# A change to a kernel

A Trainium2 kernel in Tile for eight cores. Each change is traced through the code before it is run; then its result is given, and at the end why.

## The inputs

From the reference program:

~~~python
D_MODEL = 1024
BATCH = 1
SEQ = 1024
DEPTH = 1
ATT_HEADS = 8
ATT_HEAD_DIM = D_MODEL // ATT_HEADS // 2
ATT_V_DIM = 2 * ATT_HEAD_DIM
ATT_WIDTH = ATT_HEADS * ATT_V_DIM
Q_BLOCK = 128
SSM_WIDTH = D_MODEL // 2
SSM_GROUP = 16
SSM_GROUPS = SSM_WIDTH // SSM_GROUP
SSM_STATE = 64
DT_MIN = 1e-3
DT_MAX = 1e-1
N_BRANCHES = 2
SPLIT_SIZES = [ATT_WIDTH] * 4 + [SSM_WIDTH] * 2 + [D_MODEL] * N_BRANCHES
IN_WIDTH = sum(SPLIT_SIZES)
EPS = 1e-5
kernel_name = 'hybrid_diffattn_s5_gated_block'
_first_inputs = setup_float32
_narrow_inputs = setup_float32
~~~

The reference program's inputs, by name, type and shape, before any split over the cores:

~~~text
x: bfloat16 [1, 1024, 1024]
norm_g: bfloat16 [1, 1024]
w_in: bfloat16 [1, 1024, 7168]
lambda_q1: bfloat16 [1, 64]
lambda_k1: bfloat16 [1, 64]
lambda_q2: bfloat16 [1, 64]
lambda_k2: bfloat16 [1, 64]
subln_g: bfloat16 [1, 128]
w_o_att: bfloat16 [1, 1024, 1024]
ssm_lambda_re: bfloat16 [1, 32, 64]
ssm_lambda_im: bfloat16 [1, 32, 64]
ssm_log_dt: bfloat16 [1, 32]
ssm_b_re: bfloat16 [1, 32, 64, 16]
ssm_b_im: bfloat16 [1, 32, 64, 16]
ssm_c_re: bfloat16 [1, 32, 16, 64]
ssm_c_im: bfloat16 [1, 32, 16, 64]
ssm_d: bfloat16 [1, 32, 16]
w_glu: bfloat16 [1, 512, 512]
b_glu: bfloat16 [1, 512]
w_o_ssm: bfloat16 [1, 512, 1024]
w_out: bfloat16 [1, 1024, 1024]
final_g: bfloat16 [1024]
~~~

## The kernel

This version passes the check below. Parts that the changes do not touch are left out, as marked.

~~~python
import functools
import math
import numpy as np
import concourse.bass as bass
from concourse import mybir
from concourse.kernels.custom_comms.operand import DstId, remote_transfer
from concourse.libnrt import PhysicalAddress, get_dma_mask_from_physical, logical_to_physical_core_id
BF = mybir.dt.bfloat16
F32 = mybir.dt.float32
HF = mybir.dt.float16
I32 = mybir.dt.int32
OP = mybir.AluOpType
AF = mybir.ActivationFunctionType
AX = mybir.AxisListType
CORES = [list(range(8))]
P = 128
EPS = 1e-5
RG = ("core_a", "core_b", "hbm")
MAGIC = 12582912.0
# ... lines 20 to 32 left out
def routes(lg, node):
    first = lg - lg % 8
    cores = [logical_to_physical_core_id(first + r, node, trn_type="TRN2") for r in range(8)]
    me = cores[lg % 8]
    allowed = [get_dma_mask_from_physical(me, d) for d in cores]
    taken, pair = 0, [0] * 8
    for r in sorted(range(8), key=lambda r: bin(allowed[r]).count("1")):
        free = [e for e in range(16) if (allowed[r] & ~taken) >> e & 1][:2]
# ... lines 41 to 43 left out
    for d in cores:
        pa = PhysicalAddress.from_phys(d)
        ids.append(DstId(rid=pa.rid, pnc=pa.pnc))
    return lg % 8, ids, pair, allowed
def scatter(tc, cc, sem, parts):
    for arm in tc.SwitchCoreId([mybir.EngineType.Pool]):
        rank, ids, pair, _ = routes(arm.logical, arm.node_id_4)
        tr = []
        for r in range(8):
            src, dst = parts(rank, r)
            tr.append(remote_transfer(dst_ids=[ids[r]], dma_engine_mask=pair[r], remote_sem=sem.sem, src=src, dst=dst))
        cc.remote_dma_fused(tr)
def kernel(tc, ins, outs):
    nc = tc.nc
    out = outs[0]
    V, S, G, T = nc.vector, nc.scalar, nc.gpsimd, nc.tensor
    D = nc.sync
    pid = nc.partition_id()
    slopes = nc.inline_tensor(
        np.array([[2.0 ** -(h + 1)] for h in range(8)], dtype=np.float32), name="alibi_slopes"
    )
    u_dr = nc.dram_tensor("u_chunks", [P, 512], BF)
    y_dr = nc.dram_tensor("y_rows", [1024, 64], BF)
    from contextlib import ExitStack
    with ExitStack() as es:
        cp = es.enter_context(tc.tile_pool(name="const", bufs=1))
        wk = es.enter_context(tc.tile_pool(name="work", bufs=2))
        wk3 = es.enter_context(tc.tile_pool(name="work3", bufs=3))
        sp = es.enter_context(tc.tile_pool(name="ssm", bufs=1))
        E = mybir.EngineType
# ... lines 74 to 79 stand in the diff
        w_in = ins["w_in"][0].rearrange("(t p) n -> p t n", p=P)
        wqk = cp.tile([P, 8, 256], BF, name="wqk", tag="wqk")
        wvz = cp.tile([P, 8, 256], BF, name="wvz")
        wuz = cp.tile([P, 8, 128], BF, name="wuz")
        wg = cp.tile([P, 8, 256], BF, name="wg")
        off128 = pid * 128
        off64 = pid * 64
        def load_w(dst, base, n=128):
            D.dma_start(out=dst, in_=w_in[:, :, bass.ds((off128 if n == 128 else off64) + base, n)])
        lre = cp.tile([P, 2], BF, name="lre")
        lim = cp.tile([P, 2], BF, name="lim")
        ldt = cp.tile([P, 2], BF, name="ldt")
        g8 = cp.tile([8, P], BF, name="g8")
# ... lines 93 to 99 stand in the diff
        S.dma_start(out=g8[:], in_=ins["norm_g"][0].rearrange("(t p) -> t p", p=P))
        for i in range(4):
            D.dma_start(out=xt[:, i, :], in_=x3[:, i, :])
        load_w(wqk[:, :, 0:128], 0)
        load_w(wqk[:, :, 128:256], 1024)
        for i in range(4, 8):
            D.dma_start(out=xt[:, i, :], in_=x3[:, i, :])
        load_w(wuz[:, :, 0:64], 4096, 64)
        load_w(wuz[:, :, 64:128], 4608, 64)
        load_w(wvz[:, :, 0:128], 2048)
        load_w(wvz[:, :, 128:256], 3072)
        bre = cp.tile([P, 2, 16], BF, name="bre")
        bim = cp.tile([P, 2, 16], BF, name="bim")
        cnat = cp.tile([64, 2, 2, 64], BF, name="cnat")
        dcol = cp.tile([16, 4], BF, name="dcol")
        D.dma_start(out=bre[:], in_=ins["ssm_b_re"][0].rearrange("(q g) p h -> (g p) q h", g=2))
        D.dma_start(out=bim[:], in_=ins["ssm_b_im"][0].rearrange("(q g) p h -> (g p) q h", g=2))
        for ri, nm in enumerate(("ssm_c_re", "ssm_c_im")):
            D.dma_start(out=cnat[:, ri, 0, :], in_=ins[nm][0].rearrange("g h p -> (g h) p"))
        D.dma_start(out=dcol[:], in_=ins["ssm_d"][0].rearrange("g h -> h g"), allow_slow_non_contiguous=True)
        sublb = cp.tile([P, 128], BF, name="sublb")
        D.dma_start(out=sublb[:], in_=ins["subln_g"][0].partition_broadcast(P))
        lamv = cp.tile([P, 4, 64], BF, name="lamv")
        for k, nm in enumerate(("lambda_q1", "lambda_k1", "lambda_q2", "lambda_k2")):
            D.dma_start(out=lamv[:, k, :], in_=ins[nm][0].partition_broadcast(P))
        load_w(wg[:, :, 0:128], 5120)
        load_w(wg[:, :, 128:256], 6144)
        bgl = cp.tile([P, 4], BF, name="bgl")
        D.dma_start(out=bgl[:], in_=ins["b_glu"][0].rearrange("(t p) -> p t", p=P), allow_slow_non_contiguous=True)
        w_o = cp.tile([P, 8, 1024], BF, name="w_o")
        w_glu = cp.tile([P, 4, 512], BF, name="w_glu")
        w_os = cp.tile([P, 4, 1024], BF, name="w_os")
        w_out = cp.tile([P, 8, 1024], BF, name="w_out")
        xres = cp.tile([P, 1024], BF, name="xres")
        fgb = cp.tile([P, 1024], BF, name="fgb")
        def load_late():
            D.dma_start(out=w_glu[:], in_=ins["w_glu"][0].rearrange("(t p) n -> p t n", p=P))
            D.dma_start(out=w_os[:], in_=ins["w_o_ssm"][0].rearrange("(t p) n -> p t n", p=P))
            D.dma_start(out=w_o[:], in_=ins["w_o_att"][0].rearrange("(t p) n -> p t n", p=P))
# ... lines 139 to 146 stand in the diff
        wz = cp.tile([P, 512], BF, name="wz")
# ... lines 148 to 164 stand in the diff
        NA = NE + 128
        cnt = st("cnt", [P, NA])
        G.iota(cnt[:, 0:9], pattern=[[1, 9]], base=0, channel_multiplier=0, allow_small_or_imprecise_dtypes=True)
        G.iota(cnt[:, 9:NE], pattern=[[-1, 8]], base=7, channel_multiplier=0, allow_small_or_imprecise_dtypes=True)
        G.iota(cnt[:, NE:NA], pattern=[[8, 128]], base=0, channel_multiplier=0, allow_small_or_imprecise_dtypes=True)
        G.iota(mast[:], pattern=[[1, 1024]], base=-896, channel_multiplier=-1, allow_small_or_imprecise_dtypes=True)
        G.affine_select(out=mast[:], in_=mast[:], compare_op=OP.is_ge, fill=-1e30, base=896, pattern=[[-1, 1024]], channel_multiplier=1)
        lref, limf, ldtf, dt_ = st("lref", [P, 2]), st("limf", [P, 2]), st("ldtf", [P, 2]), st("dt_", [P, 2])
        dre, th0, rr = st("dre", [P, 2]), st("th0", [P, 2]), st("rr", [P, 2])
        V.tensor_copy(idh[:], idf[:])
        V.tensor_copy(idb[:], idf[:])
        V.tensor_copy(ldtf[:], ldt[:])
        G.tensor_tensor(dt_[:], ebase[:], ldtf[:], OP.pow)
        V.tensor_scalar(lref[:], lre[:], -1e-4, None, OP.min)
        V.tensor_copy(limf[:], lim[:])
        V.tensor_tensor(th0[:], limf[:], dt_[:], OP.mult)
        V.tensor_tensor(dre[:], lref[:], dt_[:], OP.mult)
        V.tensor_scalar(th0[:], th0[:], 1.0 / (2.0 * math.pi), None, OP.mult)
        V.tensor_scalar(rr[:], th0[:], MAGIC, None, OP.add)
        V.tensor_scalar(rr[:], rr[:], -MAGIC, None, OP.add)
        V.tensor_tensor(th0[:], th0[:], rr[:], OP.subtract)
        ang, angr, trg = st("ang", [P, 4, NA]), st("angr", [P, 4, NA]), st("trg", [P, 4, NA])
        for q in range(2):
            for sc in range(2):
                V.tensor_scalar(ang[:, sc * 2 + q, :], cnt[:], th0[:, q:q + 1], 0.25 * sc, OP.mult, OP.add)
        xT = cp.tile([P, 8, 1024], HF, name="xT")
        ms = cp.tile([P, 8], F32, name="ms")
        rstd = cp.tile([P, 8], F32, name="rstd")
        gTf = cp.tile([P, 8], F32, name="gTf")
        tps = {}
        def scale_w(w, ts=range(8)):
            wh = w[:].bitcast(HF)
            for t in ts:
                V.tensor_scalar(wh[:, t, :], w[:, t, :], gTf[:, t:t + 1], None, OP.mult)
            return wh
        def scale_w_act(w):
            wh = w[:].bitcast(HF)
            for t in range(8):
                S.activation(wh[:, t, :], w[:, t, :], AF.Copy, scale=gTf[:, t:t + 1])
            return wh
        def square(i):
            junk = wk3.tile([P, 1024], BF, name="junk", tag="scr")
            S.activation(junk[:], xt[:, i, :], AF.Square, scale=1.0 / 32.0, accum_out=ms[:, i:i + 1])
            G.tensor_scalar(ms[:, i:i + 1], ms[:, i:i + 1], EPS, None, OP.add)
            G.tensor_tensor(rstd[:, i:i + 1], ms[:, i:i + 1], nhalf[:, 0:1], OP.pow)
        def flip(i):
            xn = wk3.tile([P, 1024], HF, name="xn")
            V.tensor_scalar(xn[:], xt[:, i, :], rstd[:, i:i + 1], None, OP.mult)
            tps[i] = ps.tile([P, 8, P], HF, name="tp", tag="ps")
            for t in range(8):
                T.transpose(tps[i][:, t, :], xn[:, t * P:(t + 1) * P], idh[:])
        def flipped(i):
            V.tensor_copy(xT[:, :, i * P:(i + 1) * P], tps.pop(i)[:])
        qz = cp.tile([P, 2, 1024], HF, name="qz")
        kT = cp.tile([P, 1024], HF, name="kT")
        us = cp.tile([64, 8, P], BF, name="us")
        zsT = cp.tile([P, 1024], BF, name="zsT")
        def proj(w, cols, h):
            acc = ps.tile([P, 512], F32, name="acc", tag="ps")
            for t in range(8):
                T.matmul(acc[:], lhsT=w[:, t, cols], rhs=xT[:, t, h * 512:h * 512 + 512], start=t == 0, stop=t == 7)
            return acc
        def q_out(acc, h):
            hs = slice(h * 512, h * 512 + 512)
            S.activation(qz[:, 0, hs], acc[:], AF.Copy, scale=m01[:, 0:1])
            V.tensor_scalar(qz[:, 1, hs], acc[:], m01[:, 1:2], None, OP.mult)
        def k_out(acc, h):
            S.copy(kT[:, h * 512:h * 512 + 512], acc[:])
        def uz_out(pu, h):
            hs = slice(h * 512, h * 512 + 512)
            V.tensor_copy(us[:, :, 64 * h:64 * h + 64], pu[0:64, :].rearrange("p (c j) -> p j c", j=8))
            zt = wk3.tile([P, 512], F32, name="zt", tag="scr")
# ... lines 237 to 298 stand in the diff
            pv = ps.tile([P, 256], F32, name="pv", tag="ps")
            for t in range(8):
                T.matmul(pv[:], lhsT=xT[:, t, i * P:(i + 1) * P], rhs=wvz_h[:, t, :], start=t == 0, stop=t == 7)
            V.tensor_copy(v_sb[:, i, :], pv[:, 0:128])
            th = wk.tile([P, 128], F32, name="th")
            S.activation(th[:], pv[:, 128:256], AF.Tanh, scale=0.5)
# ... lines 305 to 311 stand in the diff
        att_r = cp.tile([P, 8, P], BF, name="att_r")
        allo = cp.tile([P, 8, 1024], BF, name="allo", tag="xa")
        cc = es.enter_context(
            tc.collective(replica_groups=CORES, shared_outs=[y_r[:], zs_r[:], sg_r[:], att_r[:], allo[:]], sems=8)
        )
        s0, s1, s2, s3 = cc.sems[0:4]
        attT = cp.tile([P, 8, P], BF, name="attT")
        live = {}
        def scores(i):
            nk = P * (i + 1)
            a = live[i] = {"pr": []}
            mn = wk3.tile([P, 2], F32, name="mn")
            ls = wk3.tile([P, 2], F32, name="ls")
            for c in range(2):
                s_ps = pb.tile([P, 1024], F32, name="s_ps", tag="pb")
                for k0 in range(0, nk, 512):
                    k1 = min(nk, k0 + 512)
                    T.matmul(s_ps[:, k0:k1], lhsT=qz[:, c, i * P:(i + 1) * P], rhs=kT[:, k0:k1], start=True, stop=True)
                s_sb = wk.tile([P, 1024], F32, name="s_sb")
                V.tensor_tensor_reduce(s_sb[:, 0:nk], s_ps[:, 0:nk], mast[:, 1024 - nk:1024], -1.0, 3.0e38, OP.add, OP.min, mn[:, c:c + 1])
# ... lines 332 to 337 stand in the diff
            V.tensor_scalar(rl[:, 3:4], rl[:, 0:1], 1.0 / math.sqrt(128.0), None, OP.mult)
            a["dg"] = wk3.tile([P, P], BF, name="dg")
            G.tensor_scalar(a["dg"][:], idf[:], rl[:, 2:3], nlam[:, 0:1], OP.mult, OP.mult)
        def probs(i):
            a = live[i]
            a["pT"] = wk.tile([P, 8, P], BF, name="pT")
            for k0 in range(0, i + 1, 4):
                k1 = min(i + 1, k0 + 4)
                pp = ps.tile([P, 4, P], F32, name="pp", tag="ps")
                for kt in range(k0, k1):
                    T.matmul(pp[:, kt - k0, :], lhsT=a["pr"][0][:, kt * P:(kt + 1) * P], rhs=idh[:], start=True, stop=False)
                    T.matmul(pp[:, kt - k0, :], lhsT=a["pr"][1][:, kt * P:(kt + 1) * P], rhs=a["dg"][:], start=False, stop=True)
                if k0 == 0:
                    V.tensor_copy(a["pT"][:, k0:k1, :], pp[:, 0:k1 - k0, :])
                else:
                    S.copy(a["pT"][:, k0:k1, :], pp[:, 0:k1 - k0, :])
        def values(i):
            a = live[i]
            po = ps.tile([P, P], F32, name="po", tag="ps")
            for kt in range(i + 1):
                T.matmul(po[:], lhsT=a["pT"][:, kt, :], rhs=v_sb[:, kt, :], start=kt == 0, stop=kt == i)
            oj = wk.tile([P, P], F32, name="oj")
            oms = wk3.tile([P, 2], F32, name="oms")
            S.activation(oj[:], po[:], AF.Square, scale=a["rl"][:, 3:4], accum_out=oms[:, 0:1])
            G.tensor_scalar(oms[:, 0:1], oms[:, 0:1], EPS, None, OP.add)
# ... lines 363 to 370 stand in the diff
            V.tensor_copy(attT[:, i, :], tp2[:])
        sg = cp.tile([P, 8, 2, P], HF, name="sg")
        def gate(k):
# ... lines 374 to 401 stand in the diff
        G.tensor_tensor(t2[:], lb, i3, OP.mult)
        G.tensor_tensor(t1[:], t1[:], t2[:], OP.add)
        G.tensor_tensor(cr[:], t1[:], den[:], OP.mult)
        G.tensor_tensor(t1[:], lb, l3, OP.mult)
        G.tensor_tensor(t2[:], nre[:], i3, OP.mult)
        G.tensor_tensor(t1[:], t1[:], t2[:], OP.subtract)
        G.tensor_tensor(ci[:], t1[:], den[:], OP.mult)
        bbr, bbi, u1, u2 = (st(n, [P, 2, 16]) for n in ("bbr", "bbi", "u1", "u2"))
        crb, cib = cr[:].to_broadcast([P, 2, 16]), ci[:].to_broadcast([P, 2, 16])
        G.tensor_tensor(u1[:], bre[:], crb, OP.mult)
        G.tensor_tensor(u2[:], bim[:], cib, OP.mult)
        G.tensor_tensor(bbr[:], u1[:], u2[:], OP.subtract)
# ... lines 414 to 424 stand in the diff
            G.tensor_scalar(bb[:, g2:4:2, 1, :], bbi[:], msk[:, g2, 0:1], None, OP.mult)
        for ri in range(2):
            G.tensor_copy(cnat[:, ri, 1, :], cnat[:, ri, 0, :])
        ct = st("ct", [P, 2, 2, 16])
        def c_flip():
            for ri in range(2):
                pc = ps.tile([P, 64], BF, name="pc", tag="ps")
                T.transpose(pc[:], cnat[:, ri, :, :], idb[0:64, 0:64])
# ... lines 433 to 442 stand in the diff
        w1, w2 = st("w1", [P, 2, 9, 16]), st("w2", [P, 2, 9, 16])
        def powers(t, a, n):
            return t[:, :, a:a + n].unsqueeze(3).to_broadcast([P, 2, n, 16])
        def spread(ap, n):
            return ap.unsqueeze(2).to_broadcast([P, 2, n, 16])
        for ri, (a, b, op) in enumerate(((bbr, bbi, OP.subtract), (bbi, bbr, OP.add))):
# ... lines 449 to 454 stand in the diff
            G.tensor_tensor(h2[:], powers(li, 0, 9), spread(ct[:, :, b, :], 9), OP.mult)
# ... lines 456 to 538 stand in the diff
            T.matmul(py[:, g, :], lhsT=ut[:, g, :], rhs=toep[:, g, :], start=True, stop=False)
            for ri, sst in enumerate((ssr, ssi)):
# ... lines 541 to 600 stand in the diff
            for n in range(4):
# ... lines 602 to 618 stand in the diff
            hs = slice(512 * h, 512 * h + 512)
            for t in range(8):
                T.matmul(po2[:, hs], lhsT=mT[:, t, :], rhs=w_out[:, t, hs], start=t == 0, stop=t == 7)
# ... lines 622 to 634 stand in the diff
            rank, ids, _, allowed = routes(arm.logical, arm.node_id_4)
            total = sum(bin(routes(arm.logical - rank + r, arm.node_id_4)[3][0]).count("1") for r in range(8))
            for k in range(NP):
                cc.remote_dma_fused(
                    [remote_transfer(dst_ids=[ids[0]], dma_engine_mask=allowed[0], remote_sem=cc.sems[4 + k].sem, src=ob[rows[k], :], dst=allo[rows[k], rank, :])]
                )
            if rank == 0:
                for k in range(NP):
                    cc.wait_inc(cc.sems[4 + k], total, acquire=[allo[rows[k]]])
        o3 = out[0].rearrange("(r p) d -> p r d", p=P)
        for k in range(NP):
            with tc.If(pid == 0):
                D.dma_start(out=o3[rows[k]], in_=allo[rows[k]])
~~~

## The check

Each version is built for the chip and then run in the instruction-level simulator with its race detector on. The run must end, and the outputs must be finite and agree with the reference within bounds. A version can fail by a data race, a semaphore race, a deadlock, NaN or inf, wrong values, a read of memory that it has not written, or a refusal by the build. The simulator fills memory that was never written with NaN and refuses most reads of bytes that still belong to an earlier tile. Tile gives a tile its slot at its first write; tiles of one tag take their slots in the order in which the code first writes them, while other ready work may be reordered; a deadlock over slots is found when the kernel is built.

## Change 1, to the kernel above

~~~diff
--- before.py
+++ after.py
@@ -74,6 +74,11 @@
         pb = es.enter_context(tc.tile_pool(name="psb", bufs=2, space=bass.MemoryType.PSUM))
         ps = es.enter_context(tc.tile_pool(name="pss", bufs=4, space=bass.MemoryType.PSUM))
         st = lambda nm, shp, dt=F32, tag=None: sp.tile(shp, dt, name=nm, tag=tag or nm)
+        order = tc.manual_schedule(engines={E.PE, E.DVE, E.Activation, E.Pool})
+        order.__enter__()
+        nhalf = cp.tile([P, 8], F32, name="nhalf")
+        V.memset(nhalf[:], -0.5)
+        S.activation(nhalf[:, 4:5], nhalf[:, 0:1], AF.Sin)
         x2 = ins["x"][0]
         xt = cp.tile([P, 8, 1024], BF, name="xt", tag="xa")
         x3 = x2.rearrange("(i p) d -> p i d", p=P)
@@ -93,7 +98,7 @@
         slope = cp.tile([P, 1], F32, name="slope")
         ldt_src = ins["ssm_log_dt"][0].rearrange("(q g) -> g q", g=2)
         for g2 in range(2):
-            S.dma_start(out=ldt[64 * g2:64 * g2 + 64, :], in_=ldt_src[g2].partition_broadcast(64), allow_slow_non_contiguous=True)
+            G.dma_start(out=ldt[64 * g2:64 * g2 + 64, :], in_=ldt_src[g2].partition_broadcast(64), allow_slow_non_contiguous=True)
         S.dma_start(out=lre[:], in_=ins["ssm_lambda_re"][0].rearrange("(q g) p -> (g p) q", g=2), allow_slow_non_contiguous=True)
         S.dma_start(out=lim[:], in_=ins["ssm_lambda_im"][0].rearrange("(q g) p -> (g p) q", g=2), allow_slow_non_contiguous=True)
         S.dma_start(out=slope[:], in_=slopes[bass.ds(pid, 1), :].squeeze(0).partition_broadcast(P))
@@ -139,8 +144,6 @@
             D.dma_start(out=w_out[:], in_=ins["w_out"][0].rearrange("(t p) n -> p t n", p=P))
             D.dma_start(out=xres[:], in_=x2[bass.ds(off128, 128), :])
             D.dma_start(out=fgb[:], in_=ins["final_g"][:].partition_broadcast(P))
-        order = tc.manual_schedule(engines={E.PE, E.DVE, E.Activation, E.Pool})
-        order.__enter__()
         idf = cp.tile([P, P], F32, name="idf")
         idb = cp.tile([P, P], BF, name="idb")
         idh = cp.tile([P, P], HF, name="idh")
@@ -148,17 +151,14 @@
         V.memset(wz[:], 0.0)
         V.memset(idf[:], 1.0)
         G.affine_select(out=idf[:], in_=idf[:], compare_op=OP.is_equal, fill=0.0, base=0, pattern=[[-1, P]], channel_multiplier=1)
-        nhalf = cp.tile([P, 8], F32, name="nhalf")
-        V.memset(nhalf[:], -0.5)
         m01 = cp.tile([P, 2], F32, name="m01")
         V.memset(m01[:], 0.0)
         V.memset(m01[0:64, 0:1], 0.125)
         V.memset(m01[64:128, 1:2], 0.125)
         ebase = cp.tile([P, 2], F32, name="ebase")
         V.memset(ebase[:], math.e)
-        S.activation(nhalf[:, 4:5], nhalf[:, 0:1], AF.Sin)
         warm = ps.tile([P, 512], F32, name="warm", tag="ps")
-        for k in range(14):
+        for k in range(16):
             T.matmul(warm[:], lhsT=wz[:, 0:128], rhs=wz[:], start=True, stop=True)
         mast = cp.tile([P, 1024], F32, name="mast")
         NE = 17
@@ -237,62 +237,6 @@
             S.activation(zt[64:128, :], pu[64:128, :], AF.Tanh, scale=0.5)
             V.scalar_tensor_tensor(zsT[64:128, hs], zt[64:128, :], 1.0, pu[64:128, :], OP.add, OP.mult)
         QC, KC, AC = slice(0, 128), slice(128, 256), slice(0, 128)
-        square(0)
-        square(1)
-        flip(0)
-        V.tensor_scalar(angr[:], ang[:], MAGIC, None, OP.add)
-        flip(1)
-        gps = ps.tile([P, 8], BF, name="gps", tag="ps")
-        T.transpose(gps[:], g8[:], idb[0:8, 0:8])
-        V.tensor_scalar(angr[:], angr[:], -MAGIC, None, OP.add)
-        flipped(0)
-        V.tensor_tensor(ang[:], ang[:], angr[:], OP.subtract)
-        V.tensor_copy(gTf[:], gps[:])
-        square(2)
-        flip(2)
-        flipped(1)
-        square(3)
-        flip(3)
-        flipped(2)
-        wqk_h = scale_w(wqk, range(0, 4))
-        flipped(3)
-        scale_w(wqk, range(4, 8))
-        S.activation(trg[:], ang[:], AF.Sin, scale=2.0 * math.pi * (1.0 - 2e-7))
-        square(4)
-        square(5)
-        pq = proj(wqk_h, QC, 0)
-        flip(4)
-        flip(5)
-        square(6)
-        square(7)
-        q_out(pq, 0)
-        pk = proj(wqk_h, KC, 0)
-        flipped(4)
-        flip(6)
-        flipped(5)
-        flip(7)
-        S.activation(mast[:], mast[:], AF.Copy, scale=slope[:, 0:1])
-        k_out(pk, 0)
-        flipped(6)
-        flipped(7)
-        wuz_h = scale_w(wuz)
-        pq = proj(wqk_h, QC, 1)
-        pk = proj(wqk_h, KC, 1)
-        q_out(pq, 1)
-        k_out(pk, 1)
-        order.__exit__(None, None, None)
-        ljunk = cp.tile([P, 64], F32, name="ljunk")
-        lsum = cp.tile([P, 2], F32, name="lsum")
-        for k in range(2):
-            V.tensor_tensor_reduce(ljunk[:], lamv[:, 2 * k, :], lamv[:, 2 * k + 1, :], 1.0, 0.0, OP.mult, OP.add, lsum[:, k:k + 1])
-        lexp = cp.tile([P, 2], F32, name="lexp")
-        S.activation(lexp[:], lsum[:], AF.Exp)
-        lam_init = 0.8 - 0.6 * math.exp(-0.3 * 0)
-        nlam = cp.tile([P, 1], F32, name="nlam")
-        V.tensor_tensor(nlam[:], lexp[:, 1:2], lexp[:, 0:1], OP.subtract)
-        V.tensor_scalar(nlam[:], nlam[:], -lam_init, None, OP.add)
-        subl = cp.tile([P, 128], F32, name="subl")
-        V.tensor_scalar(subl[:], sublb[:], 0.5 * (1.0 - lam_init), None, OP.mult)
         v_sb = cp.tile([P, 8, P], BF, name="v_sb")
         zg = cp.tile([P, 8, P], BF, name="zg")
         def vz_tile(i):
@@ -305,7 +249,6 @@
             zz = wk.tile([P, 128], F32, name="zz")
             V.scalar_tensor_tensor(zz[:], th[:], 1.0, pv[:, 128:256], OP.add, OP.mult)
             G.tensor_tensor(zg[:, i, :], zz[:], subl[:], OP.mult)
-        load_late()
         y_r = cp.tile([P, 8, 64], BF, name="y_r")
         zs_r = cp.tile([P, 4, P], BF, name="zs_r")
         sg_r = cp.tile([P, 8, 2, P], HF, name="sg_r")
@@ -332,6 +275,10 @@
                 pr = wk.tile([P, 1024], HF, name=f"pr{c}")
                 S.activation(pr[:, 0:nk], s_sb[:, 0:nk], AF.Exp, bias=mn[:, c:c + 1], scale=-1.0, accum_out=ls[:, c:c + 1])
                 a["pr"].append(pr)
+            a["ls"] = ls
+        def norms(i):
+            a = live[i]
+            ls = a["ls"]
             rl = a["rl"] = wk3.tile([P, 4], F32, name="rl")
             V.reciprocal(rl[:, 0:2], ls[:])
             V.tensor_tensor(rl[:, 2:3], ls[:, 0:1], rl[:, 1:2], OP.mult)
@@ -363,8 +310,11 @@
             G.tensor_tensor(oms[:, 1:2], oms[:, 0:1], nhalf[:, 0:1], OP.pow)
             ors = wk3.tile([P, 1], F32, name="ors")
             G.tensor_tensor(ors[:], oms[:, 1:2], a["rl"][:, 0:1], OP.mult)
+            a["ors"], a["po"] = ors, po
+        def gated(i):
+            a = live[i]
             a["at"] = wk.tile([P, P], BF, name="at")
-            V.scalar_tensor_tensor(a["at"][:], po[:], ors[:], zg[:, i, :], OP.mult, OP.mult)
+            V.scalar_tensor_tensor(a["at"][:], a["po"][:], a["ors"][:], zg[:, i, :], OP.mult, OP.mult)
         def turned(i):
             tp2 = ps.tile([P, P], BF, name="tp2", tag="ps")
             T.transpose(tp2[:], live.pop(i)["at"][:], idb[:])
@@ -374,28 +324,64 @@
             gi, h = divmod(k, 2)
             pg = proj(wg_h, slice(gi * P, gi * P + P), h)
             S.activation(sg[:, 4 * h:4 * h + 4, gi, :], pg[:].rearrange("p (s q) -> p s q", q=P), AF.Tanh, scale=0.5)
-        order = tc.manual_schedule(engines={E.PE})
-        order.__enter__()
-        scores(3)
-        for h in range(2):
-            uz_out(proj(wuz_h, AC, h), h)
-        ut = st("ut", [P, 4, P], BF)
-        u_jhgc = u_dr[:, :].rearrange("(j h) (g c) -> g h j c", h=16, c=P)
-        for g in range(4):
-            D.dma_start(out=u_jhgc[g], in_=us[16 * g:16 * g + 16, :, :])
-        D.dma_start(out=ut[:].rearrange("p g c -> p (g c)"), in_=u_dr[:, :])
-        wvz_h = scale_w_act(wvz)
-        ex, lr, li = st("ex", [P, 2, NE]), st("lr", [P, 2, NE]), st("li", [P, 2, NE])
-        for q in range(2):
-            S.activation(ex[:, q, :], cnt[:, 0:NE], AF.Exp, scale=dre[:, q:q + 1])
-        G.tensor_tensor(lr[:], ex[:], trg[:, 2:4, 0:NE], OP.mult)
-        G.tensor_tensor(li[:], ex[:], trg[:, 0:2, 0:NE], OP.mult)
+        load_late()
+        msk = st("msk", [P, 2, 2])
+        G.memset(msk[:], 0.0)
+        for g2 in range(2):
+            G.memset(msk[64 * g2:64 * g2 + 64, g2, 0:1], 1.0)
+            G.memset(msk[64 * g2:64 * g2 + 64, g2, 1:2], -1.0)
+        toep = st("toep", [P, 4, P], BF)
+        G.memset(toep[:], 0.0)
         den, t1, t2, nre, cr, ci = (st(n, [P, 2, 1]) for n in ("den", "t1", "t2", "nre", "cr", "ci"))
         l3, i3 = lref[:].unsqueeze(2), limf[:].unsqueeze(2)
         G.tensor_tensor(t1[:], l3, l3, OP.mult)
         G.tensor_tensor(t2[:], i3, i3, OP.mult)
         G.tensor_tensor(den[:], t1[:], t2[:], OP.add)
         V.reciprocal(den[:], den[:])
+        hb = st("hb", [P, 4])
+        square(0)
+        square(1)
+        flip(0)
+        V.tensor_scalar(angr[:], ang[:], MAGIC, None, OP.add)
+        flip(1)
+        gps = ps.tile([P, 8], BF, name="gps", tag="ps")
+        T.transpose(gps[:], g8[:], idb[0:8, 0:8])
+        V.tensor_scalar(angr[:], angr[:], -MAGIC, None, OP.add)
+        flipped(0)
+        V.tensor_tensor(ang[:], ang[:], angr[:], OP.subtract)
+        V.tensor_copy(gTf[:], gps[:])
+        square(2)
+        flip(2)
+        flipped(1)
+        square(3)
+        flip(3)
+        flipped(2)
+        wqk_h = scale_w(wqk, range(0, 4))
+        flipped(3)
+        scale_w(wqk, range(4, 8))
+        S.activation(trg[:], ang[:], AF.Sin, scale=2.0 * math.pi * (1.0 - 2e-7))
+        S.activation(mast[:], mast[:], AF.Copy, scale=slope[:, 0:1])
+        square(4)
+        square(5)
+        pq = proj(wqk_h, QC, 0)
+        flip(4)
+        square(6)
+        flip(5)
+        square(7)
+        q_out(pq, 0)
+        pk = proj(wqk_h, KC, 0)
+        flipped(4)
+        flip(6)
+        flipped(5)
+        flip(7)
+        k_out(pk, 0)
+        flipped(6)
+        flipped(7)
+        ex, lr, li = st("ex", [P, 2, NE]), st("lr", [P, 2, NE]), st("li", [P, 2, NE])
+        for q in range(2):
+            S.activation(ex[:, q, :], cnt[:, 0:NE], AF.Exp, scale=dre[:, q:q + 1])
+        G.tensor_tensor(lr[:], ex[:], trg[:, 2:4, 0:NE], OP.mult)
+        G.tensor_tensor(li[:], ex[:], trg[:, 0:2, 0:NE], OP.mult)
         G.tensor_scalar(nre[:], lr[:, :, 1:2], -1.0, None, OP.add)
         lb = li[:, :, 1:2]
         G.tensor_tensor(t1[:], nre[:], l3, OP.mult)
@@ -414,11 +400,6 @@
         G.tensor_tensor(u1[:], bim[:], crb, OP.mult)
         G.tensor_tensor(u2[:], bre[:], cib, OP.mult)
         G.tensor_tensor(bbi[:], u1[:], u2[:], OP.add)
-        msk = st("msk", [P, 2, 2])
-        G.memset(msk[:], 0.0)
-        for g2 in range(2):
-            G.memset(msk[64 * g2:64 * g2 + 64, g2, 0:1], 1.0)
-            G.memset(msk[64 * g2:64 * g2 + 64, g2, 1:2], -1.0)
         bb = st("bb", [P, 4, 2, 16], BF)
         for g2 in range(2):
             G.tensor_scalar(bb[:, g2:4:2, 0, :], bbr[:], msk[:, g2, 0:1], None, OP.mult)
@@ -433,10 +414,14 @@
                 pc4 = pc[:].rearrange("p (q g h) -> p q g h", q=2, g=2)
                 for g2 in range(2):
                     V.tensor_copy(ct[64 * g2:64 * g2 + 64, :, ri, :], pc4[64 * g2:64 * g2 + 64, :, g2, :])
+        wuz_h = scale_w(wuz)
+        pq = proj(wqk_h, QC, 1)
+        scores(3)
+        q_out(pq, 1)
+        pk = proj(wqk_h, KC, 1)
         c_flip()
-        for i in range(4):
-            vz_tile(i)
-        wg_h = scale_w_act(wg)
+        k_out(pk, 1)
+        wvz_h = scale_w_act(wvz)
         winT = st("winT", [P, 2, 2, P], BF)
         hwt = st("hwt", [P, 4, 2, 9, 16], BF)
         win = st("win", [P, 2, 2, 8, 16], BF)
@@ -449,6 +434,28 @@
             G.tensor_tensor(w1[:, :, 0:8], powers(lr, 9, 8), spread(a[:], 8), OP.mult)
             G.tensor_tensor(w2[:, :, 0:8], powers(li, 9, 8), spread(b[:], 8), OP.mult)
             G.tensor_tensor(win[:, :, ri], w1[:, :, 0:8], w2[:, :, 0:8], op)
+        ljunk = cp.tile([P, 64], F32, name="ljunk")
+        lsum = cp.tile([P, 2], F32, name="lsum")
+        for k in range(2):
+            V.tensor_tensor_reduce(ljunk[:], lamv[:, 2 * k, :], lamv[:, 2 * k + 1, :], 1.0, 0.0, OP.mult, OP.add, lsum[:, k:k + 1])
+        lexp = cp.tile([P, 2], F32, name="lexp")
+        S.activation(lexp[:], lsum[:], AF.Exp)
+        lam_init = 0.8 - 0.6 * math.exp(-0.3 * 0)
+        nlam = cp.tile([P, 1], F32, name="nlam")
+        V.tensor_tensor(nlam[:], lexp[:, 1:2], lexp[:, 0:1], OP.subtract)
+        V.tensor_scalar(nlam[:], nlam[:], -lam_init, None, OP.add)
+        subl = cp.tile([P, 128], F32, name="subl")
+        V.tensor_scalar(subl[:], sublb[:], 0.5 * (1.0 - lam_init), None, OP.mult)
+        uz_out(proj(wuz_h, AC, 0), 0)
+        norms(3)
+        scores(2)
+        uz_out(proj(wuz_h, AC, 1), 1)
+        ut = st("ut", [P, 4, P], BF)
+        u_jhgc = u_dr[:, :].rearrange("(j h) (g c) -> g h j c", h=16, c=P)
+        for g in range(4):
+            D.dma_start(out=u_jhgc[g], in_=us[16 * g:16 * g + 16, :, :])
+        D.dma_start(out=ut[:].rearrange("p g c -> p (g c)"), in_=u_dr[:, :])
+        vz_tile(0)
         for ri, (a, b, op) in enumerate(((0, 1, OP.subtract), (1, 0, OP.add))):
             h1, h2 = st(f"h1{ri}", [P, 2, 9, 16], tag=("zr", "yr")[ri]), st(f"h2{ri}", [P, 2, 9, 16], tag=("zi", "yi")[ri])
             G.tensor_tensor(h1[:], powers(lr, 0, 9), spread(ct[:, :, a, :], 9), OP.mult)
@@ -456,83 +463,99 @@
             G.tensor_tensor(h1[:], h1[:], h2[:], op)
             for g2 in range(2):
                 S.activation(hwt[:, g2:4:2, ri].rearrange("p g n h -> p g (n h)"), h1[:].rearrange("p q n h -> p q (n h)"), AF.Copy, scale=msk[:, g2, ri:ri + 1])
+        dd = st("dd", [16, 4, 16])
+        G.tensor_tensor(dd[:], idf[0:16, 0:16].unsqueeze(1).to_broadcast([16, 4, 16]), dcol[:].unsqueeze(2).to_broadcast([16, 4, 16]), OP.mult)
+        vz_tile(1)
+        G.tensor_scalar(hb[:], bgl[:], 0.5, None, OP.mult)
+        vz_tile(2)
+        norms(2)
+        scores(7)
+        wg_h = scale_w_act(wg)
         probs(3)
-        scores(2)
+        vz_tile(3)
         vz_tile(4)
         values(3)
-        probs(2)
-        scores(7)
-        vz_tile(5)
-        turned(3)
-        values(2)
-        vz_tile(6)
-        scatter(tc, cc, s0, lambda me, r: (zsT[64:128, r * P:(r + 1) * P], zs_r[64 * (me % 2):64 * (me % 2) + 64, me // 2, :]))
-        cc.wait_inc(s0, 16, acquire=[zs_r[:]], expected_ns=3000)
         pw = ps.tile([P, 4, P], BF, name="pw", tag="ps")
         for q in range(2):
             for ri in range(2):
                 T.transpose(pw[:, q * 2 + ri, :], win[:, q, ri].rearrange("p j h -> p (j h)"), idb[:])
         V.tensor_copy(winT[:].rearrange("p q r m -> p (q r) m"), pw[:])
+        norms(7)
+        scores(6)
+        gated(3)
+        probs(2)
+        turned(3)
+        vz_tile(5)
         pk2 = ps.tile([16, 4, P], F32, name="pk2", tag="ps")
         for g in range(4):
             for ri in range(2):
                 T.matmul(pk2[:, g, :], lhsT=bb[:, g, ri, :], rhs=hwt[:, g, ri, 0:8, :].rearrange("p n h -> p (n h)"), start=ri == 0, stop=ri == 1)
         gk = st("gk", [16, 4, P], BF)
         V.tensor_copy(gk[:], pk2[:])
-        dd = st("dd", [16, 4, 16])
-        G.tensor_tensor(dd[:], idf[0:16, 0:16].unsqueeze(1).to_broadcast([16, 4, 16]), dcol[:].unsqueeze(2).to_broadcast([16, 4, 16]), OP.mult)
         V.tensor_tensor(gk[:, :, 0:16], pk2[:, :, 0:16], dd[:], OP.add)
-        toep = st("toep", [P, 4, P], BF)
-        G.memset(toep[:], 0.0)
         for j in range(8):
             nc.sync.dma_start(out=toep[16 * j:16 * j + 16, :, 16 * j:P], in_=gk[:, :, 0:P - 16 * j])
+        values(2)
+        probs(7)
+        vz_tile(6)
         vz_tile(7)
-        turned(2)
-        probs(7)
-        scores(6)
-        gate(0)
         values(7)
+        norms(6)
+        scores(5)
+        gated(2)
+        gated(7)
         px = ps.tile([P, 2, 2, P], F32, name="px", tag="ps")
         for g in range(4):
             q, g2 = divmod(g, 2)
             for ri in range(2):
                 T.matmul(px[64 * g2:64 * g2 + 64, ri, q, :], lhsT=winT[:, q, ri, 64 * g2:64 * g2 + 64], rhs=ut[:, g, :], start=True, stop=True)
         xs = st("xs", [P, 2, 2, P])
-        V.tensor_copy(xs[:], px[:])
+        S.copy(xs[:], px[:])
         sn, cs = trg[:, 0:2, NE:NA], trg[:, 2:4, NE:NA]
         a1, a2 = st("a1", [P, 2, P]), st("a2", [P, 2, P])
         zr, zi = st("zr", [P, 2, P]), st("zi", [P, 2, P])
-        V.tensor_tensor(a1[:], xs[:, 0], cs, OP.mult)
+        G.tensor_tensor(a1[:], xs[:, 0], cs, OP.mult)
         G.tensor_tensor(a2[:], xs[:, 1], sn, OP.mult)
-        V.tensor_tensor(zr[:], a1[:], a2[:], OP.add)
+        G.tensor_tensor(zr[:], a1[:], a2[:], OP.add)
         b1, b2 = st("b1", [P, 2, P]), st("b2", [P, 2, P])
-        V.tensor_tensor(b1[:], xs[:, 1], cs, OP.mult)
+        G.tensor_tensor(b1[:], xs[:, 1], cs, OP.mult)
         G.tensor_tensor(b2[:], xs[:, 0], sn, OP.mult)
-        V.tensor_tensor(zi[:], b1[:], b2[:], OP.subtract)
+        G.tensor_tensor(zi[:], b1[:], b2[:], OP.subtract)
+        probs(6)
+        turned(2)
+        turned(7)
+        gate(0)
+        values(6)
         yr, yi = st("yr", [P, 2, P]), st("yi", [P, 2, P])
         for q in range(2):
             rho = ex[:, q, 8:9].to_broadcast([P, P])
             V.tensor_tensor_scan(yr[:, q, :], rho, zr[:, q, :], 0.0, OP.mult, OP.add)
             V.tensor_tensor_scan(yi[:, q, :], rho, zi[:, q, :], 0.0, OP.mult, OP.add)
+        norms(5)
+        scores(4)
+        gated(6)
+        probs(5)
+        turned(6)
+        gate(1)
+        values(5)
         ssr = st("ssr", [P, 2, P], BF)
         ssi = st("ssi", [P, 2, P], BF)
-        V.memset(ssr[:, :, 0:1], 0.0)
-        V.memset(ssi[:, :, 0:1], 0.0)
+        G.memset(ssr[:, :, 0:1], 0.0)
+        G.memset(ssi[:, :, 0:1], 0.0)
         M = P - 1
-        V.tensor_tensor(a1[:], yr[:], cs, OP.mult)
+        G.tensor_tensor(a1[:], yr[:], cs, OP.mult)
         G.tensor_tensor(a2[:], yi[:], sn, OP.mult)
-        V.tensor_tensor(ssr[:, :, 1:P], a1[:, :, 0:M], a2[:, :, 0:M], OP.subtract)
-        V.tensor_tensor(b1[:], yi[:], cs, OP.mult)
+        G.tensor_tensor(ssr[:, :, 1:P], a1[:, :, 0:M], a2[:, :, 0:M], OP.subtract)
+        G.tensor_tensor(b1[:], yi[:], cs, OP.mult)
         G.tensor_tensor(b2[:], yr[:], sn, OP.mult)
-        V.tensor_tensor(ssi[:, :, 1:P], b1[:, :, 0:M], b2[:, :, 0:M], OP.add)
-        probs(6)
-        scores(5)
-        gate(1)
-        turned(7)
-        values(6)
-        probs(5)
-        scores(4)
+        G.tensor_tensor(ssi[:, :, 1:P], b1[:, :, 0:M], b2[:, :, 0:M], OP.add)
+        norms(4)
+        scores(1)
+        gated(5)
+        probs(4)
+        turned(5)
         gate(2)
+        values(4)
         py = ps.tile([P, 4, P], F32, name="py", tag="ps")
         for g in range(4):
             q = g // 2
@@ -541,60 +564,59 @@
                 T.matmul(py[:, g, :], lhsT=sst[:, q, :], rhs=hwt[:, g, ri, 1:9, :].rearrange("p n h -> p (n h)"), start=False, stop=ri == 1)
         yv, y2, y3, ygl = st("yv", [P, 512], tag="xs"), st("y2", [P, 512]), st("y3", [P, 512]), st("ygl", [P, 8, 4, 16], BF)
         pyf = py[:].rearrange("p g m -> p (g m)")
-        V.tensor_copy(yv[:], pyf)
-        V.tensor_tensor(y2[:], yv[:], yv[:], OP.mult)
-        V.tensor_scalar(y2[:], y2[:], 0.044715, 1.0, OP.mult, OP.add)
-        V.tensor_tensor(y3[:], y2[:], yv[:], OP.mult)
+        S.copy(yv[:], pyf)
+        S.activation(y2[:], pyf, AF.Square)
+        G.tensor_scalar(y2[:], y2[:], 0.044715, 1.0, OP.mult, OP.add)
+        G.tensor_tensor(y3[:], y2[:], yv[:], OP.mult)
+        norms(1)
+        scores(0)
+        gated(4)
+        probs(1)
+        turned(4)
+        gate(3)
         S.activation(y2[:], y3[:], AF.Tanh, scale=math.sqrt(2.0 / math.pi))
-        V.tensor_scalar(y2[:], y2[:], 0.5, 0.5, OP.mult, OP.add)
-        V.tensor_tensor(
+        V.scalar_tensor_tensor(
             ygl[:].rearrange("p i g h -> p g i h"),
             y2[:].rearrange("p (g i h) -> p g i h", g=4, i=8),
+            1.0,
             yv[:].rearrange("p (g i h) -> p g i h", g=4, i=8),
+            OP.add,
             OP.mult,
         )
-        turned(6)
-        values(5)
-        probs(4)
-        scores(1)
-        gate(3)
+        D.dma_start(out=y_dr[:, :].rearrange("(c i) f -> c (i f)", i=8), in_=ygl[:].rearrange("c i g h -> c (i g h)"))
+        scatter(tc, cc, s0, lambda me, r: (zsT[64:128, r * P:(r + 1) * P], zs_r[64 * (me % 2):64 * (me % 2) + 64, me // 2, :]))
+        cc.wait_inc(s0, 16, acquire=[zs_r[:]], expected_ns=3000)
+        values(1)
+        norms(0)
+        probs(0)
+        gated(1)
+        turned(1)
+        scatter(tc, cc, s2, lambda me, r: (y_dr[r * P:(r + 1) * P, :], y_r[:, me, :]))
+        cc.wait_inc(s2, 16, acquire=[y_r[:]], expected_ns=3000)
+        values(0)
+        gated(0)
+        turned(0)
         scatter(tc, cc, s1, lambda me, r: (sg[:, r].rearrange("p g q -> p (g q)"), sg_r[:, me].rearrange("p g q -> p (g q)")))
         cc.wait_inc(s1, 16, acquire=[sg_r[:]], expected_ns=3000)
-        D.dma_start(out=y_dr[:, :].rearrange("(c i) f -> c (i f)", i=8), in_=ygl[:].rearrange("c i g h -> c (i g h)"))
-        scatter(tc, cc, s2, lambda me, r: (y_dr[r * P:(r + 1) * P, :], y_r[:, me, :]))
-        cc.wait_inc(s2, 16, acquire=[y_r[:]], expected_ns=3000)
-        turned(5)
-        values(4)
-        probs(1)
-        scores(0)
-        values(1)
-        turned(4)
-        probs(0)
-        turned(1)
-        values(0)
+        scatter(tc, cc, s3, lambda me, r: (attT[:, r, :], att_r[:, me, :]))
+        cc.wait_inc(s3, 16, acquire=[att_r[:]], expected_ns=3000)
+        yT = st("yT", [P, 4, P], BF, tag="a1")
+        gth = st("gth", [P, 4, P], tag="y2")
+        yz = st("yz", [P, 4, P], tag="y3")
+        ysT = st("ysT", [P, 4, P], BF, tag="b1")
         yf = y_r[:].rearrange("p r f -> p (r f)")
         pyt = ps.tile([P, 4, P], BF, name="pyt", tag="ps")
         for t in range(4):
             T.transpose(pyt[:, t, :], yf[:, t * P:(t + 1) * P], idb[:])
-        yT = st("yT", [P, 4, P], BF, tag="a1")
-        V.tensor_copy(yT[:], pyt[:])
-        hb = st("hb", [P, 4])
-        G.tensor_scalar(hb[:], bgl[:], 0.5, None, OP.mult)
+        V.tensor_scalar(yT[:], pyt[:], 0.5, None, OP.mult)
         pgl = ps.tile([P, 4, P], F32, name="pgl", tag="ps")
-        gth = st("gth", [P, 4, P], tag="y2")
         for n in range(4):
             for t in range(4):
                 T.matmul(pgl[:, n, :], lhsT=w_glu[:, t, n * P:(n + 1) * P], rhs=yT[:, t, :], start=t == 0, stop=t == 3)
         for n in range(4):
             S.activation(gth[:, n, :], pgl[:, n, :], AF.Tanh, scale=0.5, bias=hb[:, n:n + 1])
-        G.tensor_scalar(gth[:], gth[:], 0.25, 0.25, OP.mult, OP.add)
-        yz = st("yz", [P, 4, P], tag="y3")
-        G.tensor_tensor(yz[:], yT[:], zs_r[:], OP.mult)
-        ysT = st("ysT", [P, 4, P], BF, tag="b1")
-        V.tensor_tensor(ysT[:], gth[:], yz[:], OP.mult)
-        turned(0)
-        scatter(tc, cc, s3, lambda me, r: (attT[:, r, :], att_r[:, me, :]))
-        cc.wait_inc(s3, 16, acquire=[att_r[:]], expected_ns=3000)
+        V.scalar_tensor_tensor(yz[:], yT[:], 0.25, zs_r[:], OP.mult, OP.mult)
+        V.scalar_tensor_tensor(ysT[:], gth[:], 1.0, yz[:], OP.add, OP.mult)
         mss = cp.tile([P, 8, P], F32, name="mss", tag="wqk")
         for h in range(2):
             pm = ps.tile([P, 4, P], F32, name="pm", tag="ps")
@@ -602,17 +624,17 @@
                 for t in range(4):
                     T.matmul(pm[:, n, :], lhsT=w_os[:, t, (4 * h + n) * P:(4 * h + n + 1) * P], rhs=ysT[:, t, :], start=t == 0, stop=t == 3)
             V.scalar_tensor_tensor(mss[:, 4 * h:4 * h + 4, :], sg_r[:, 4 * h:4 * h + 4, 1, :], 1.0, pm[:], OP.add, OP.mult)
-        order.__exit__(None, None, None)
         mT = cp.tile([P, 8, P], BF, name="mT")
-        for h in range(2):
-            pa = ps.tile([P, 4, P], F32, name="pa", tag="ps")
-            for n in range(4):
+        for h in range(4):
+            pa = ps.tile([P, 2, P], F32, name="pa", tag="ps")
+            for n in range(2):
                 for t in range(8):
-                    T.matmul(pa[:, n, :], lhsT=w_o[:, t, (4 * h + n) * P:(4 * h + n + 1) * P], rhs=att_r[:, t, :], start=t == 0, stop=t == 7)
-            ma = wk3.tile([P, 4, P], F32, name="ma", tag="scr")
-            V.scalar_tensor_tensor(ma[:], sg_r[:, 4 * h:4 * h + 4, 0, :], 1.0, pa[:], OP.add, OP.mult)
-            V.tensor_tensor(mT[:, 4 * h:4 * h + 4, :], ma[:], mss[:, 4 * h:4 * h + 4, :], OP.add)
+                    T.matmul(pa[:, n, :], lhsT=w_o[:, t, (2 * h + n) * P:(2 * h + n + 1) * P], rhs=att_r[:, t, :], start=t == 0, stop=t == 7)
+            ma = wk3.tile([P, 2, P], F32, name="ma", tag="scr")
+            V.scalar_tensor_tensor(ma[:], sg_r[:, 2 * h:2 * h + 2, 0, :], 1.0, pa[:], OP.add, OP.mult)
+            V.tensor_tensor(mT[:, 2 * h:2 * h + 2, :], ma[:], mss[:, 2 * h:2 * h + 2, :], OP.add)
         xo = wk.tile([P, 1024], F32, name="xo", tag="s_sb")
+        xg = wk.tile([P, 1024], F32, name="xg", tag="s_sb")
         fss = cp.tile([P, 2], F32, name="fss")
         po2 = pb.tile([P, 1024], F32, name="po2", tag="pb")
         for h in range(2):
@@ -622,13 +644,15 @@
             V.scalar_tensor_tensor(xo[:, hs], po2[:, hs], 0.5, xres[:, hs], OP.mult, OP.add)
             fj = wk3.tile([P, 512], F32, name="fj", tag="scr")
             S.activation(fj[:], xo[:, hs], AF.Square, scale=1.0 / 32.0, accum_out=fss[:, h:h + 1])
+            V.tensor_tensor(xg[:, hs], xo[:, hs], fgb[:, hs], OP.mult)
         fms = cp.tile([P, 1], F32, name="fms")
-        G.tensor_tensor(fms[:], fss[:, 0:1], fss[:, 1:2], OP.add)
-        G.tensor_scalar(fms[:], fms[:], EPS, None, OP.add)
+        V.scalar_tensor_tensor(fms[:], fss[:, 0:1], EPS, fss[:, 1:2], OP.add, OP.add)
         frs = cp.tile([P, 1], F32, name="frs")
         G.tensor_tensor(frs[:], fms[:], nhalf[:, 0:1], OP.pow)
         ob = cp.tile([P, 1024], BF, name="ob")
-        V.scalar_tensor_tensor(ob[:], xo[:], frs[:], fgb[:], OP.mult, OP.mult)
+        V.tensor_scalar(ob[:, 0:512], xg[:, 0:512], frs[:], None, OP.mult)
+        S.activation(ob[:, 512:1024], xg[:, 512:1024], AF.Copy, scale=frs[:])
+        order.__exit__(None, None, None)
         NP = 4
         rows = [slice(k * P // NP, (k + 1) * P // NP) for k in range(NP)]
         for arm in tc.SwitchCoreId([mybir.EngineType.Pool]):
~~~

### Trace

1. Hunks in order.
- Manual order over PE, DVE, Activation and Pool, `nhalf` and its `Sin` move to the top.
- `ldt` loads go from `S` to `G`.
- Warm matmuls go from 14 to 16.
- The projection block moves below the helper definitions, so `allo` (tag `xa`) and `tc.collective` are now traced before `square(0)`.
- `scores` splits off `norms`; `values` splits off `gated`, which keeps `po` (tag `ps`, 4 slots) live longer.
- `load_late`, `msk`, `toep`, `den` and `hb` move up.
- `c_flip`, `vz_tile`, the weight scalings and all attention stages are reordered. Tags: `pr0`, `pr1`, `s_sb`, `pT`, `at` (2 slots); `rl`, `dg`, `ls` (3); `pb` (2).
- SSM operations move between DVE, Pool and Activation.
- The GELU factor 0.5 moves from `y2` to `yT`; the gate is folded.
- The scatters are reordered s0, s2, s1, s3.
- `pa` becomes four tiles of [P,2,P]; `xg` (tag `s_sb`) is new; `ob` is written by two engines; the order ends after `ob`.

2. Definitions before use. `wvz_h` precedes `vz_tile(0)`, `subl` and `nlam` precede `vz_tile(0)` and `norms(3)`, and `wg_h` precedes `gate(0)`. `ct` is filled by `c_flip` before `h1` reads it. `msk` is written at the top, before `bb` and `hwt`. `hb` is written by `G.tensor_scalar(hb[:], bgl[:], ...)` before the `gth` activations. `toep` is zeroed before its eight DMAs. Each name has a prior writer.

3. Does `scores(3)` read unwritten columns? It uses `qz[:, c, 384:512]` and `kT[:, 0:512]`, both from half 0, written by `q_out(pq, 0)` and `k_out(pk, 0)`. `scores(2)` also stays in half 0. `scores(7)` needs half 1, and `q_out(pq, 1)` and `k_out(pk, 1)` stand earlier. `mast` is scaled before `square(4)`.

4. First section, slots of `ps`. `pq`, tp4, tp5 and `pk` fill four. `flip(6)` needs one: `q_out(pq, 0)` precedes it and frees one, and `flipped(4)` frees another. `flip(7)` follows `flipped(5)`. Later `pq`, `pk` and the two `pc` make four; `q_out(pq, 1)` already freed the first. No cycle there.

5. Three score sets are live: `scores(3)`, `scores(2)`, `scores(7)`, then `probs(3)`, with two `pr0` slots. Can the ordered streams deadlock? The exp of `scores(7)` on Activation waits for `probs(3)` on PE. PE first issues the matmuls of `scores(7)`, whose `pb` slots are freed by DVE's reduces of `scores(2)`. Those reduces write `s_sb` freed by the exps of `scores(3)`, earlier on Activation. PE then reaches `probs(3)`, needing `pr` of 3, `dg` of 3 (Pool, `norms(3)`) and a `ps` slot. The `pv` of `vz_tile(2)` was drained by operations before `scores(7)` on both readers. `probs(3)` therefore runs and the exp is released: a stall, not a cycle.

6. Same for `scores(6)` with `probs(2)` after it. Exp(6) waits for PE's `probs(2)`. PE has before it `values(3)`, the `pw` transposes and `scores(6)`. The `s_sb` of 6 needs exp(7), already released by step 5. `probs(2)` needs a slot while `po` of 3 and perhaps `pw` are held; `pv` of 3 and 4 are drained earlier on DVE and Activation. So `probs(2)` runs. `scores(5)` stands after `probs(7)`, `scores(4)` after `probs(6)`, `scores(1)` after `probs(5)` and `scores(0)` after `probs(4)`; each has a freed slot already.

7. Held `po`. After `values(2)` come two `pp`, two `pv` and `po` of 7 before `gated(2)`. With one slot held, three cycle; each drain stands before the next need on its engine (`V.tensor_copy` then `S.copy` in `probs`, then the `vz_tile` reads). At the end two `po` are held until `gated(2)` and `gated(7)`, while `px` takes a third. Later `po` of 4 and `py` coexist, with `pp` and `tp2` only after `gated(4)`. Four slots suffice.

8. Small rings. `at`: 3, 2, 7; the third needs `turned(3)`, earlier on PE. `at` of 6 follows `turned(2)`. `pT` of 7 follows `values(3)`. `dg` and `rl` of 6, the fourth, need `probs(3)` and `values(3)`, both earlier. `ls` of 6 needs `norms(3)`. All close.

9. SSM cross-engine chain. `S.copy(xs[:], px[:])`, Pool products, DVE scans, Pool products, PE `py`, Activation `yv`, Pool `y3`, Activation `Tanh`, DVE `ygl`. In each engine's stream the consumer lies after its producer in code, so no backward wait appears. Pool's new operands are SBUF only; `pyf` in PSUM is read by Activation, so the Trainium skill's PSUM page, which bars GpSimd from PSUM, is respected. `h1` and `h2` in tags `zr`, `yr`, `zi`, `yi` are last read by the `hwt` activations, ahead of the new first writes. `yv` on tag `xs` follows the four reads of `xs`.

10. Arithmetic. Before: (0.5t+0.5)·y. Now `ygl` = (t+1)·y and `yT` multiplies by 0.5: equal. Before: (0.25g+0.25)·yT·zs. Now `yz` = 0.25·yT·zs and `ysT` = (g+1)·yz: equal. `fms` = (f0+EPS)+f1. `xg` = xo·fgb, then times `frs`: equal. `y2` squares `pyf` directly.

11. Output part. `pa` runs h = 0..3, n = 0..1, blocks 2h+n = 0..7, each eight matmuls, all within one bank. The second group's start clears bits of the first after its last matmul, which the skill's PSUM page makes harmless to finished data. `mT` covers all eight. `xo` and `xg` take two `s_sb` slots, free after `scores(0)`. `fgb`, `xres` and `w_out` come from `load_late`.

12. Communication. All cores issue s0, s2, s1, s3 in one order, each scatter ahead of its own wait. Would a Pool wait on s0 hold anything a peer needs for its s0 send? The send stands before the wait on every core. `y_dr` is stored before the s2 scatter reads it. Semaphores keep distinct counts of 16.

13. `allo` shares slot `xa` with `xt`, and the collective naming it is traced before `square(0)` while Pool is ordered. Would entry claim the slot? If entry emitted an ordered Pool instruction claiming `allo`, it would wait for `flip(7)`, whose `rstd` comes from a later Pool `pow`: a cycle. The printed lines show no such instruction; ready signals act for peers, and a slot is taken at first write. The visible writes to `allo` are the final remote transfers, after all reads of `xt`. How entry is placed in the order is not visible, so this remains a risk rather than a finding.

14. `ldt` on the Pool queue is a plain broadcast load without transpose, which GpSimd may issue. `nhalf[:, 4:5]` is never read as a power; column 0 is.

15. Weighing. No certain fault was found. The riskiest new accesses are the third `pr0` allocation in `scores(7)`, closed by `probs(3)` needing nothing queued behind that exp, and the early `allo`, closed on the printed lines only by its first visible write at the end. The forecast is a pass, with a slot deadlock as the main alternative.

Verdict before the run: it passes the check (chance of passing: 70 in 100).

### Result

The version was refused by the build.

~~~text
AssertionError: scalar_tensor_tensor: out lowers to [[512, 128], [16, 4], [64, 8], [1, 16]], which has 3 free dimensions of more than one element; the compiler back end takes at most two besides the partition dimension (contiguous dimensions merge: slice or rearrange the operand so that they do, or issue one scalar_tensor_tensor per outer index) (the compiler back end: "ScalarTensorTensor instruction requires 2D or 3D inputs")
~~~

## Trying a fix

The message concerns the output of one `scalar_tensor_tensor`. Its four `[step, count]` pairs are 128 partitions at step 512, then 4 at step 16, 8 at step 64 and 16 at step 1. That is `ygl`, [P, 8, 4, 16], viewed as `p g i h`: g steps 16, i steps 64, h steps 1. No neighbouring pair merges, since 64·8 is not 16 and 1·16 is not 64. Three free dimensions remain where two are allowed. The change set this off by folding the former `V.tensor_tensor` on this view into `V.scalar_tensor_tensor`. The repair must keep the fused (t+1)·y and its layout with at most two free dimensions, so it issues one instruction per g. The other printed calls have at most two; the `sg_r` slices have exactly two.

~~~diff
--- before.py
+++ after.py
@@ -576,12 +576,13 @@
         gate(3)
         S.activation(y2[:], y3[:], AF.Tanh, scale=math.sqrt(2.0 / math.pi))
-        V.scalar_tensor_tensor(
-            ygl[:].rearrange("p i g h -> p g i h"),
-            y2[:].rearrange("p (g i h) -> p g i h", g=4, i=8),
-            1.0,
-            yv[:].rearrange("p (g i h) -> p g i h", g=4, i=8),
-            OP.add,
-            OP.mult,
-        )
+        for g in range(4):
+            V.scalar_tensor_tensor(
+                ygl[:, :, g, :],
+                y2[:, g * P:(g + 1) * P].rearrange("p (i h) -> p i h", i=8),
+                1.0,
+                yv[:, g * P:(g + 1) * P].rearrange("p (i h) -> p i h", i=8),
+                OP.add,
+                OP.mult,
+            )
         D.dma_start(out=y_dr[:, :].rearrange("(c i) f -> c (i f)", i=8), in_=ygl[:].rearrange("c i g h -> c (i g h)"))
         scatter(tc, cc, s0, lambda me, r: (zsT[64:128, r * P:(r + 1) * P], zs_r[64 * (me % 2):64 * (me % 2) + 64, me // 2, :]))
~~~

Each output is now 8 runs at step 64 with 16 elements at step 1, two free dimensions, and each input is 128 contiguous elements. The four instructions cover all 512 elements of `ygl` once, and stay after the `Tanh` in DVE's order, so no wait turns around. The refusal came while the code was traced, so scheduling had not been tried: a slot deadlock, above all through the early collective and `allo` on the slot of `xt`, may still show. Chance of passing: 68 in 100.

The patched version deadlocked.

~~~text
concourse.bass_interp.DeadlockException: Deadlock detected!
Tile allo_259 (needed by I-261, InstRemoteDMABroadcastHostgenTriggerAnt from kernel.py::257) is waiting for a slot of tag 'xa' of pool 'const' (bufs=1); all of that tag's slots are held by xt_124.
If the tiles on a line above must be live at the same time, raise bufs= for their tag or give some of them another tag.
Core 0, ins I-262, InstRegisterAlu from kernel.py::257 deadlocked waiting for instruction I-261, InstRemoteDMABroadcastHostgenTriggerAnt from kernel.py::257 to start in instruction I-262
Core 0, ins I-272, InstMemset from kernel.py::329 deadlocked waiting for instruction I-262, InstRegisterAlu from kernel.py::257 to start in instruction I-272
Core 0, ins I-273, InstMemset from kernel.py::331 deadlocked waiting for instruction I-272, InstMemset from kernel.py::329 to complete in instruction I-273
[cut]
~~~

### A second try, on top of the first

The first fault is gone; the deadlock it hid now shows. The message is cut after its first blocked memsets. I-261 at kernel.py::257, the remote trigger issued at the `tc.collective` entry, needs `allo` in tag `xa` (bufs=1), held by `xt_124`; I-262 and the memsets I-272 and I-273 queue behind it. Step 13 raised this and set it aside because no such instruction is printed. The change dropped the `order.__exit__` that stood ahead of the entry and moved the squares and flips below it, under one manual order that covers Pool, so the trigger precedes on Pool the `pow` operations that write `rstd`. Each `flip` needs `rstd`, and `xt` is held until `flip(7)`. The entry can follow the last reads of `xt` and still precede every scatter: after `flipped(7)`. A separate tag would cost space of unknown availability.

~~~diff
--- before.py
+++ after.py
@@ -254,9 +254,4 @@
         sg_r = cp.tile([P, 8, 2, P], HF, name="sg_r")
         att_r = cp.tile([P, 8, P], BF, name="att_r")
-        allo = cp.tile([P, 8, 1024], BF, name="allo", tag="xa")
-        cc = es.enter_context(
-            tc.collective(replica_groups=CORES, shared_outs=[y_r[:], zs_r[:], sg_r[:], att_r[:], allo[:]], sems=8)
-        )
-        s0, s1, s2, s3 = cc.sems[0:4]
         attT = cp.tile([P, 8, P], BF, name="attT")
         live = {}
@@ -378,4 +373,9 @@
         flipped(6)
         flipped(7)
+        allo = cp.tile([P, 8, 1024], BF, name="allo", tag="xa")
+        cc = es.enter_context(
+            tc.collective(replica_groups=CORES, shared_outs=[y_r[:], zs_r[:], sg_r[:], att_r[:], allo[:]], sems=8)
+        )
+        s0, s1, s2, s3 = cc.sems[0:4]
         ex, lr, li = st("ex", [P, 2, NE]), st("lr", [P, 2, NE]), st("li", [P, 2, NE])
         for q in range(2):
~~~

The trigger now stands on Pool behind all eight `pow` operations, and the squares and flips that release `xt` need nothing later on Pool, so the wait ends. The ready signals depend on the core's own work, and the first scatter comes much later. No tile or space is added. Remaining risks are a slot cycle in the reordered attention stages, which steps 5 to 8 close on recount, and races or values not yet reached. Chance of passing: 75 in 100.

The patched version passed the check.

The run confirms both mends together; the patched version was not run on a chip. The patch cures both faults: one instruction per `g` keeps the fused arithmetic, and the collective's trigger now follows the last reads of `xt`. Given up are the single `ygl` instruction and the early signals. The code also allows the entry directly after `flip(7)`.

## Why change 1 failed

The build's rule decides the refusal: `scalar_tensor_tensor` takes at most two free dimensions after contiguous ones merge. Before the change `V.tensor_tensor` wrote the same three-dimensional view, and that version passed. The limit arrived with the instruction, not with the view.

The second fault is one of slots. Entering `tc.collective` issues a remote trigger on Pool that needs the slot of `allo`, although the first printed writes to `allo` come at the end. Under a manual order on Pool, everything that the release of `xt` depends on there must stand ahead of that entry. Before the change the entry stood after all squares and flips, between two manual orders, which protected it.

On a chip. The build refuses this version, so no program exists and nothing reaches a chip.

The trace in hindsight. Step 9 went wrong. It reached "DVE `ygl`" but tested only the order of the streams and the reuse of tags, and for operand legality only Pool's and the PSUM reads. It also names the `hwt` activations as the last readers of both `h1` and `h2`; that holds for `h1` alone, since `h2` (tags `zi` and `yi`) is last read by Pool's `G.tensor_tensor(h1[:], h1[:], h2[:], op)`, which still stands ahead of the new first writes. Step 10 checked the arithmetic of the same instruction, "`ygl` = (t+1)·y", and not its shape, though the printed code gives both `[P, 8, 4, 16]` and the permutation.

Step 12 speaks of "its own wait" on Pool, but `cc.wait_inc` by default executes nothing and holds no engine; later accesses to the acquired buffers wait.

Step 13 named the right cycle, entry against `flip(7)` and a later Pool `pow`, and left it as a risk because no printed line showed the instruction. The second run showed it: the entry's trigger needs `allo`. Step 15 then took the early `allo` as closed by its first visible write at the end, which that run contradicts. The patched version enters the collective after `flipped(7)` and passed.

To carry over. When a change swaps `tensor_tensor` for `scalar_tensor_tensor`, lower each rearranged operand to its steps and counts, merge what is contiguous, and count the free dimensions that remain against the new instruction's limit of two. When it moves a collective's entry under a manual order on Pool, treat the entry as a Pool instruction that needs the slots of all its shared output tiles in SBUF, and place it after everything on Pool that the release of those slots depends on, directly or through other engines.
